# A change to a kernel

A Trainium2 kernel in raw Bass. Each change is traced through the code before it is run; then its result is given, and at the end why.

## The inputs

From the reference program:

~~~python
D_MODEL = 1024
BATCH = 1
SEQ = 256
DEPTH = 2
N_HEADS = 8
QK_NOPE_DIM = 128
QK_ROPE_DIM = 64
QK_DIM = QK_NOPE_DIM + QK_ROPE_DIM
V_HEAD_DIM = 128
Q_LORA_RANK = 384
KV_LORA_RANK = 256
ROPE_THETA = 10000.0
Q_BLOCK = 128
POOL_WINDOWS = (2, 4, 8, 16)
N_POOL_GROUPS = 4
POOL_GROUP_DIM = 128
POOL_DIM = N_POOL_GROUPS * POOL_GROUP_DIM
N_BRANCHES = 2
IN_DIM = POOL_DIM + Q_LORA_RANK + KV_LORA_RANK + QK_ROPE_DIM + N_BRANCHES * D_MODEL
SPLIT_POINTS = (POOL_DIM,
                POOL_DIM + Q_LORA_RANK,
                POOL_DIM + Q_LORA_RANK + KV_LORA_RANK,
                POOL_DIM + Q_LORA_RANK + KV_LORA_RANK + QK_ROPE_DIM)
D_FF = 2816
NORM_EPS = 1e-6
kernel_name = "macaron_gated_pool_mla_trunk"
_drawn_inputs = setup_inputs
def setup_inputs(seed: int = 0) -> dict:
    key = jax.random.key(seed)
    ks = jax.random.split(key, 24)
    f32 = jnp.float32
    def w(k, shape, fan_in):
        return jax.random.normal(k, shape, f32) * (fan_in ** -0.5)
    def gain(k, shape):
        return 1.0 + 0.02 * jax.random.normal(k, shape, f32)
    L, D = DEPTH, D_MODEL
    offsets = jax.random.randint(ks[1], (BATCH, 1), 0, 4096, dtype=jnp.int32)
    positions = offsets + jnp.arange(SEQ, dtype=jnp.int32)[None, :]
    return {
        "x": jax.random.normal(ks[0], (BATCH, SEQ, D), f32),
        "positions": positions,
        "norm_ffn1": gain(ks[2], (L, D)),
        "ffn1_up": w(ks[3], (L, D, 2 * D_FF), D),
        "ffn1_down": w(ks[4], (L, D_FF, D), D_FF),
        "norm_mix": gain(ks[5], (L, D)),
        "w_in": w(ks[6], (L, D, IN_DIM), D),
        "b_gate": 0.02 * jax.random.normal(ks[7], (L, N_BRANCHES * D), f32),
        "pool_maps": w(ks[8], (L, N_POOL_GROUPS, POOL_GROUP_DIM, POOL_GROUP_DIM), POOL_GROUP_DIM),
        "pool_scale": 1.0 + 0.1 * jax.random.normal(ks[9], (L, POOL_DIM), f32),
        "w_pool_proj": w(ks[10], (L, POOL_DIM, D), POOL_DIM),
        "q_latent_norm": gain(ks[11], (L, Q_LORA_RANK)),
        "w_uq": w(ks[12], (L, Q_LORA_RANK, N_HEADS * QK_DIM), Q_LORA_RANK),
        "kv_latent_norm": gain(ks[13], (L, KV_LORA_RANK)),
        "w_ukv": w(ks[14], (L, KV_LORA_RANK, N_HEADS * (QK_NOPE_DIM + V_HEAD_DIM)), KV_LORA_RANK),
        "w_attn_proj": w(ks[15], (L, N_HEADS * V_HEAD_DIM, D), N_HEADS * V_HEAD_DIM),
        "w_out": w(ks[16], (L, D, D), D),
        "norm_ffn2": gain(ks[17], (L, D)),
        "ffn2_up": w(ks[18], (L, D, 2 * D_FF), D),
        "ffn2_down": w(ks[19], (L, D_FF, D), D_FF),
        "final_norm": gain(ks[20], (D,)),
    }
def setup_inputs(seed=0):
    import zlib
    import numpy as np
    out = dict(_drawn_inputs(seed))
    spreads = {}
    factors = {'norm_ffn1': 4.667,
     'norm_mix': 4.07,
     'b_gate': 8.0,
     'q_latent_norm': 8.0,
     'kv_latent_norm': 8.0,
     'norm_ffn2': 5.67,
     'final_norm': 2.956}
    for name, (base, spread) in spreads.items():
        noise = np.random.default_rng([zlib.crc32(name.encode()), seed]).standard_normal(out[name].shape)
        drawn = base * np.exp(spread * noise) if base else spread * noise
        out[name] = __import__('jax').numpy.asarray(drawn.astype(out[name].dtype))
    for name, factor in factors.items():
        out[name] = (out[name] * factor).astype(out[name].dtype)
    return out
~~~

## The kernel

This version passes the check below. Parts that the changes do not touch are left out, as marked.

~~~python
import numpy as np
from contextlib import ExitStack
import concourse.bass as bass
from concourse import mybir
F32 = mybir.dt.float32
F32R = mybir.dt.float32r
I32 = mybir.dt.int32
ACT = mybir.ActivationFunctionType
ALU = mybir.AluOpType
AX = mybir.AxisListType
P = 128
S, D, DEPTH = 256, 1024, 2
TB = S // P
KD = D // P
HEADS, NOPE, ROPE, VD = 8, 128, 64, 128
QK = NOPE + ROPE
QR, KVR = 384, 256
WINDOWS = (2, 4, 8, 16)
PG = len(WINDOWS)
RAMP = max(WINDOWS)
POOL = PG * P
FF = 2816
EPS = 1e-6
THETA = 10000.0
SCALE = float(QK) ** -0.5
MASKED = -1e30
CH = 256
NCH = FF // CH
KCH = CH // P
GROUP = 2048
RING = 3
N512 = 512
PAIRS = HEADS // 2
C_POOL, C_Q, C_KV, C_GATE = 0, POOL, POOL + QR, POOL + QR + KVR + ROPE
KVW = KVR + ROPE
FFN_GROUPS = 3 * NCH
M_Q, M_KV, M_POOL, M_G0, M_G1, M_G2, M_MAPS, M_G3 = 0, 2, 4, 6, 8, 10, 12, 13
M_PAIR = 15
M_PP = M_PAIR + 2 * PAIRS
M_AP = M_PP + 2
M_WO = M_AP + 4
MIX_GROUPS = M_WO + 4
MIX0 = FFN_GROUPS
FFN2_0 = FFN_GROUPS + MIX_GROUPS
GROUPS = 2 * FFN_GROUPS + MIX_GROUPS
UPS = (NCH, 1, NCH - 1)
assert GROUPS % RING == 0 and FFN2_0 % RING == 0 and FFN_GROUPS % RING == 0
ROUND = 1.5 * 2.0 ** 23
TWO_PI = (6.28125, float(np.float32(0.0019350051879882812)), 3.0199159819344e-07)
PI_LOW = float(np.nextafter(np.float32(np.pi), np.float32(0)))
ROT_STEPS = 5 + TB + 2 * 8 + 6
QN, QRO, KN, VV = range(4)
PART_ORDER = [(p, part) for p in range(2) for part in (QN, QRO, KN, VV)]
PART_ORDER += [(2, QN), (2, QRO), (2, KN), (3, QN), (3, QRO), (2, VV), (3, KN), (3, VV)]
GU_BANK, TR_BANK = 4, 6
NORM_T_BANK = ((6, 7), (0, 2))
MERGE_T_BANK = ((6, 7), (3, 1))
def shape_constants():
    ident = np.eye(P, dtype=np.float32)
    causal = np.where(np.arange(P)[:, None] >= np.arange(P)[None, :], 0.0, MASKED).astype(np.float32)
    t = np.arange(S)
    window = np.zeros((S, PG, S), np.float32)
    inv_count = np.zeros((PG, S), np.float32)
    for g, w in enumerate(WINDOWS):
        inside = (t[:, None] <= t[None, :]) & (t[:, None] > t[None, :] - w)
        count = np.minimum(t + 1, w)
        window[:, g] = inside - np.eye(S) * count[None, :]
        inv_count[g] = np.float32(1.0) / count.astype(np.float32)
    window = np.concatenate([window[:P].reshape(P, -1), window[P:, :, P:].reshape(P, -1)], axis=1)
    half = ROPE // 2
    freq = np.float32(THETA) ** (-np.arange(0, ROPE, 2, dtype=np.float32) / np.float32(ROPE))
    freq = freq.astype(np.float32)
    quarter = np.float32(np.pi / 2)
    freq_f = np.tile(freq, 4)[:, None] * np.ones((1, S), np.float32)
    phase_f = np.repeat([quarter, quarter, 0, 0], half)[:, None] * np.ones((1, S), np.float32)
    sign_f = np.repeat([1, 1, -1, 1], half)[:, None] * np.ones((1, S), np.float32)
    freq_t = np.tile(freq, 4 * TB)[None] * np.ones((P, 1), np.float32)
    phase_t = np.tile(np.repeat([quarter, quarter, 0, 0], half), TB)[None] * np.ones((P, 1), np.float32)
    sign_t = np.tile(np.repeat([1, 1, -1, 1], half), TB)[None] * np.ones((P, 1), np.float32)
    rotary = np.stack([np.concatenate([a, b], axis=1) for a, b in
                       ((freq_f, freq_t), (phase_f, phase_t), (sign_f, sign_t))], axis=1)
    return {
        "c_ident": ident, "c_causal": causal, "c_window": window.astype(np.float32),
        "c_inv_count": np.ascontiguousarray(inv_count[None, :, :RAMP]), "c_rotary": rotary.astype(np.float32),
    }
class Event:
    def __init__(self, sem, per_layer, first=0):
        self.sem, self.per_layer, self.first = sem, per_layer, first
    def upto(self, layer, n):
        return layer * self.per_layer + (n + self.first)
def trunk(nc, x_in, positions, gains, ffn1_up, ffn1_down, w_in, b_gate, pool_maps, pool_scale,
          w_pool_proj, q_latent_norm, w_uq, kv_latent_norm, w_ukv, w_attn_proj, w_out,
          ffn2_up, ffn2_down, c_ident, c_causal, c_window, c_inv_count, c_rotary, out):
    with ExitStack() as ctx:
        def sb(name, shape, dt=F32):
            return ctx.enter_context(nc.sbuf_tensor(name, shape, dt))
        def sem(name):
            return ctx.enter_context(nc.semaphore(name))
        def event(name, per_layer, first=0):
            return Event(sem(name), per_layer, first)
# ... lines 101 to 118 left out
        gain = sb("gain", [P, D])
        lat_gain = sb("lat_gain", [P, QR + KVR])
        angle = sb("angle", [P, 2 * S])
        rot = sb("rot", [P, 2 * S])
        pscale = sb("pscale", [P, DEPTH, PG])
        stat = sb("stat", [P, 32])
        psum = ctx.enter_context(nc.psum_tensor("psum", [P, 8, N512], F32))
# ... lines 126 to 132 left out
        kvlat_s = xs[:, 1, 0:TB * 3 * P].rearrange("p (t n) -> p t n", t=TB)
        rot_a = xs[:, 1, 3 * S:3 * S + TB * ROPE].rearrange("p (t n) -> p t n", t=TB)
        rot_b = xs[:, 1, 3 * S + TB * ROPE:3 * S + 2 * TB * ROPE].rearrange("p (t n) -> p t n", t=TB)
        qlT, kvT, krT = latT[:, :, 0:3, :], latT[:, :, 3:5, :], latT[:, :, 5, :]
        rot_f = rot[:, 0:S]
        rot_t = rot[:, S:2 * S].rearrange("p (t c n) -> p t c n", t=TB, c=2)
        def pair(p, part):
            buf = (xT, pair1)[p % 2]
            return buf[:, :, 2 * part:2 * part + 2, :]
        NSQ, NMS, NRS = 0, 2, 4
        LSQ, LMS, LRS = 6, 10, 14
        SMX, SNM, SSUM, SINV = 18, 22, 26, 28
# ... lines 145 to 157 left out
        ROWS = (slice(0, S), slice(S, 2 * S), slice(2 * S, 2 * S + P), slice(2 * S + P, 3 * S))
# ... lines 159 to 171 left out
        QUARTERS = 2 * TB
# ... lines 173 to 184 left out
        hid_hi = event("hid_hi", 2 * NCH)
        hid_lo = event("hid_lo", 2 * NCH)
        y_done = event("y_done", 3 + 2 + 3)
        q_done, kv_done, xp_done = event("q_done", 1), event("kv_done", 1), event("xp_done", 1)
        lat_sq = event("lat_sq", 2 * TB)
        lat_ms = event("lat_ms", 2)
        lat_rstd, lat_scale = event("lat_rstd", 2), event("lat_scale", 2)
        lat_normed = event("lat_normed", 2)
        krot_step = event("krot_step", 4)
        lat_tr, lat_hi, lat_lo = event("lat_tr", 2 * TB), event("lat_hi", 2 * TB), event("lat_lo", 2 * TB)
        xp_hi, xp_lo = event("xp_hi", TB), event("xp_lo", TB)
        gate_done, gate_biased, gate_sig = event("gate_done", 4), event("gate_biased", 4 * TB), event("gate_sig", 4 * TB)
        pool_done, pool_scaled = event("pool_done", 1), event("pool_scaled", 2)
        pool_hi, pool_lo = event("pool_hi", 2), event("pool_lo", 2)
        part_done = event("part_done", 2 * PAIRS)
        rope_done = event("rope_done", PAIRS)
        part_hi, part_lo = event("part_hi", 4 * PAIRS), event("part_lo", 4 * PAIRS)
        score_done = event("score_done", PAIRS)
        max_done, bias_done, exp_done = event("max_done", PAIRS), event("bias_done", PAIRS), event("exp_done", PAIRS)
        inv_done, prob_done = event("inv_done", PAIRS), event("prob_done", PAIRS)
        prob_tr, prob_hi, prob_lo = event("prob_tr", PAIRS), event("prob_hi", PAIRS), event("prob_lo", PAIRS)
        pv_done, o_hi, o_lo = event("pv_done", PAIRS), event("o_hi", PAIRS), event("o_lo", PAIRS)
        a_done, a_gated = event("a_done", 2), event("a_gated", 2 * TB)
        b_done, b_gated, merged = event("b_done", 2), event("b_gated", 2 * TB), event("merged", 2 * TB)
        mrg_tr, mrg_hi, mrg_lo = event("mrg_tr", 2 * TB), event("mrg_hi", 2 * TB), event("mrg_lo", 2 * TB)
        ups, downs = (ffn1_up, ffn2_up), (ffn1_down, ffn2_down)
        def blk(t):
            return slice(t * P, (t + 1) * P)
        def flat(v, i):
            return v[:, i].rearrange("p a n -> p (a n)")
        def products(eng, L, ev, i, t, g):
            if t == 0:
                eng.wait_ge(ev.sem, ev.upto(L, i + 1))
            else:
                eng.wait_ge(w_used.sem, w_used.upto(L, g + 1))
        def quarter(s, h, t):
            return QUARTERS * (s - 1) + TB * h + t + 1
        def normed_count(s, t):
            return TB * (s - 1) + t + 1
        def half(h):
            return slice(h * N512, (h + 1) * N512)
        def part_count(p, part):
            return PART_ORDER.index((p, part)) + 1
        def y_ready(eng, L, s, h, t):
            n = TB * h + t
            if s != 2:
                g = FFN_GROUPS if s == 1 else GROUPS
                if n == 3:
                    eng.wait_ge(w_used.sem, w_used.upto(L, g))
                else:
                    eng.wait_ge(y_done.sem, y_done.upto(L, (0 if s == 1 else 5) + n + 1))
            elif t == 0:
                eng.wait_ge(y_done.sem, y_done.upto(L, 3 + h + 1))
            else:
                eng.wait_ge(w_used.sem, w_used.upto(L, MIX0 + M_WO + 2 * h + 2))
        def tr_view(bank):
            return psum[:, bank, :].rearrange("p (k n) -> p k n", k=4)
        def hid_cols(j):
            return slice(KCH * S, 2 * KCH * S) if isinstance(j, int) and j == NCH - 1 else slice(0, KCH * S)
        def gu_group(f, j):
            return f * FFN2_0 + (1 if isinstance(j, int) and j == 0 else 3 * j)
        def part_products(eng, L, p, part):
            products(eng, L, part_done, 2 * p + part // 2, part % 2, MIX0 + M_PAIR + 2 * p + part // 2)
        def banks(b):
            return psum[:, b:b + 2, :].rearrange("p b n -> p (b n)")
        def mix_source(m, L):
            def rows(w, a, k, c0, n):
                return w[L, a * P:(a + k) * P, c0:c0 + n].rearrange("(k p) n -> p k n", p=P)
# ... lines 253 to 263 left out
            if m < M_PP:
                p, kv = (m - M_PAIR) // 2, (m - M_PAIR) % 2
                return rows(w_ukv, 0, 2, p * N512, N512) if kv else rows(w_uq, 0, 3, p * 2 * QK, 2 * QK)
            if m < M_AP:
                return rows(w_pool_proj, 0, 4, (m - M_PP) * N512, N512)
            if m < M_WO:
                i = m - M_AP
                return rows(w_attn_proj, 4 * (i // 2), 4, (i % 2) * N512, N512)
            i = m - M_WO
            return rows(w_out, 4 * (i % 2), 4, (i // 2) * N512, N512)
        def split_pieces(m):
            if m is None or m < M_PAIR or m >= M_PP or (m - M_PAIR) % 2:
                n = GROUP
                if m is not None:
                    k, w = {M_Q: (4, QR), M_KV: (4, KVW), M_MAPS: (PG, P)}.get(m if m != 1 and m != 3 else m - 1, (4, N512))
                    if M_PAIR <= m < M_PP:
                        k = 2
                    n = k * w
                return [(lambda s: s[:, 0:n], lambda s: s[:, 0:n])]
            def dst(a, b):
                return lambda s: s[:, 0:3 * N512].rearrange("p (k h n) -> p k h n", k=3, n=P)[:, :, 2:4, a:b]
            def src(a, b):
                return lambda s: s[:, 0:6 * QK].rearrange("p (k h n) -> p k h n", k=3, h=2)[:, :, :, a:b]
            h = ROPE // 2
            return [(lambda s: s[:, 0:3 * N512].rearrange("p (k h n) -> p k h n", k=3, n=P)[:, :, 0:2, :], src(0, NOPE)),
                    (dst(0, 2 * h), src(NOPE, QK)),
                    (dst(2 * h, 3 * h), src(NOPE + h, QK)),
                    (dst(3 * h, 4 * h), src(NOPE, NOPE + h))]
        block = ctx.enter_context(nc.Block())
        @block.sync
        def _(sp):
            def load(L, q, r, src, dst=None):
                if dst is None:
                    k, n = src.shape[1:]
                    dst = raw[:, r, 0:k * n].rearrange("p (k n) -> p k n", k=k)
                sp.wait_ge(w_lo_done.sem, w_lo_done.upto(L, RING * q + r + 1 - RING))
                sp.sem_inc(loads_begun, 1)
                sp.dma_start(dst, src).then_inc(raw_landed[r], 16)
            def load_up(L, f, q, r, j, a):
                src = ups[f][L, a * 4 * P:(a + 1) * 4 * P, :].rearrange("(k p) (u n) -> p k u n", p=P, u=2)
                dst = raw[:, r, :].rearrange("p (k u n) -> p k u n", k=4, u=2)
                load(L, q, r, src[:, :, 0, bass.ds(j * CH, CH)], dst[:, :, 0, :])
                sp.dma_start(dst[:, :, 1, :], src[:, :, 1, bass.ds(j * CH, CH)]).then_inc(raw_landed[r], 16)
            def load_down(L, f, q, r, j):
                load(L, q, r, downs[f][L, bass.ds(j * CH, CH), :].rearrange("(k p) n -> p k n", p=P))
            def ffn(L, f):
                q0 = f * FFN2_0 // RING
                load_up(L, f, q0, 0, 0, 0)
                load_up(L, f, q0, 1, 0, 1)
                with nc.sync.Fori(1, NCH) as j:
                    load_up(L, f, q0 + j - 1, 2, j, 0)
                    load_up(L, f, q0 + j, 0, j, 1)
                    load_down(L, f, q0 + j, 1, j - 1)
                load_down(L, f, q0 + NCH - 1, 2, NCH - 1)
            with nc.sync.Fori(0, DEPTH) as L:
                ffn(L, 0)
                for m in range(MIX_GROUPS):
                    load(L, (MIX0 + m) // RING, m % RING, mix_source(m, L))
                ffn(L, 1)
            out_v = out.rearrange("b (t p) d -> p (b t) d", p=P)
            for t in range(TB):
                sp.wait_ge(out_rows, t + 1)
                sp.dma_start(out_v[:, t], xs[:, t, :]).then_inc(out_landed, 16)
            sp.wait_ge(out_landed, 16 * TB)
        @block.gpsimd
        def _(pool):
            def broadcast(dst, src, landed):
                return pool.dma_start(dst, src.to_broadcast(list(dst.shape))).then_inc(landed, 16)
            pool.memset(half_neg[:, :], -0.5).then_inc(exponent_set, 1)
            pool.memset(neg_one[:, :], -1.0).then_inc(exponent_set, 1)
            def load_tables():
                pool.wait_ge(raw_landed[1], 32)
                pool.dma_start(rotary, c_rotary).then_inc(pos_landed, 16)
                pool.dma_start(pos_row_i, positions[0:1, :].to_broadcast([P, S])).then_inc(pos_landed, 16)
                with nc.allow_non_contiguous_dma(reason="256 positions"):
                    pool.dma_start(pos_col_i[:, :], positions.rearrange("b (t p) -> p (b t)", p=P)).then_inc(pos_landed, 16)
                pool.dma_start(causal_f, c_causal).then_inc(const_landed, 16)
                pool.dma_start(window_f, c_window).then_inc(const_landed, 16)
                broadcast(inv_count[:, :], c_inv_count, const_landed)
                with nc.allow_non_contiguous_dma(reason="1024 scales"):
                    pool.dma_start(pscale[:, :, :], pool_scale.rearrange("l (g p) -> p l g", p=P)).then_inc(const_landed, 16)
            def rsqrt(dst, src, width, done):
                return pool.tensor_tensor(dst, src, half_neg[:, 0:width], ALU.pow).then_inc(done.sem, 1)
            def norm_rsqrt(L, s):
                for t in range(TB):
                    pool.wait_ge(ms_done.sem, ms_done.upto(L, TB * s + t + 1))
                    rsqrt(stat[:, NRS + t:NRS + t + 1], stat[:, NMS + t:NMS + t + 1], 1, rstd_done)
            step = [0]
            def rot_op(ins):
                step[0] += 1
                ins.then_inc(rot_step, 1)
                pool.wait_ge(rot_step, step[0])
            def scalar(dst, a, c0, op0, c1=None, op1=None):
                if op1 is None:
                    rot_op(pool.tensor_scalar(dst, a, c0, None, op0))
                else:
                    rot_op(pool.tensor_scalar(dst, a, c0, c1, op0, op1))
            def tensor(dst, a, b, op):
                rot_op(pool.tensor_tensor(dst, a, b, op))
# ... lines 363 to 386 left out
            def normalise(L, p):
                row, st = scores[:, p % 2, :], stat2[:, p % 2, :]
                pool.wait_ge(exp_done.sem, exp_done.upto(L, p + 1))
                pool.tensor_tensor(st[:, 12:16], st[:, 8:12], neg_one[:, :], ALU.pow).then_inc(inv_done.sem, 1)
                pool.wait_ge(inv_done.sem, inv_done.upto(L, p + 1))
                for cols, i, n in ((slice(0, 2 * S), 12, S), (slice(2 * S, 3 * S), 14, P)):
                    v = row[:, cols].rearrange("p (h n) -> p h n", h=2)
                    last = pool.tensor_tensor(v, v, st[:, i:i + 2].unsqueeze(2).to_broadcast([P, 2, n]), ALU.mult)
                last.then_inc(prob_done.sem, 1)
            def gained(h, t):
                pool.tensor_tensor(xs[:, t, half(h)], x[:, t, half(h)], gain[:, half(h)],
                                   ALU.mult).then_inc(normed[h].sem, 1)
            def second_half(L, s):
                pool.wait_ge(gain_landed, (L * 3 + s) * 16)
                for t in range(TB):
                    pool.wait_ge(x_ready.sem, x_ready.upto(L, quarter(s, 1, t)))
                    gained(1, t)
            def next_gain(L, s):
                for h in range(2):
                    pool.wait_ge(normed[h].sem, normed[h].upto(L, normed_count(s, TB - 1)))
                broadcast(gain[:, :], gains[bass.ds(L * 3 + s + 1, 1), :], gain_landed)
# ... lines 408 to 444 left out
        def _(act):
            def split(L, q, r, m=None, twos=0):
                per_layer = GROUPS // RING + 2 * UPS[r]
                act.wait_ge(raw_landed[r], (L * per_layer + q + 1 + twos) * 16)
                act.wait_ge(w_used.sem, w_used.upto(L, RING * q + r + 1 - RING))
                for dst, src in split_pieces(m):
                    last = act.activation(dst(w_hi[:, r, :]), src(raw[:, r, :]), ACT.Copy)
                last.then_inc(w_hi_done.sem, 1)
            def split_mix(L, m):
                if m < MIX_GROUPS:
                    split(L, (MIX0 + m) // RING, m % RING, m, UPS[m % RING])
                else:
                    r = m - MIX_GROUPS
                    split(L, FFN2_0 // RING, r, None, UPS[r] + 1)
            def high(L, after, n, dst, src, done):
                act.wait_ge(after.sem, after.upto(L, n))
                act.activation(dst, src, ACT.Copy).then_inc(done.sem, 1)
            def squares(L, s):
                for t in range(TB):
                    act.wait_ge(x_ready.sem, x_ready.upto(L, quarter(s, 1, t)))
                    if t:
                        act.wait_ge(sq_done.sem, sq_done.upto(L, TB * s + t))
                    act.activation(square_junk, x[:, t, :], ACT.Square,
                                   accum_out=stat[:, NSQ + t:NSQ + t + 1]).then_inc(sq_done.sem, 1)
            def norm(L, s, h):
                for t in range(TB):
                    high(L, norm_tr, quarter(s, h, t), xT[:, 0, 4 * h:4 * h + 4, blk(t)],
                         tr_view(NORM_T_BANK[h][t]), norm_hi)
            def rstd(t):
                return stat[:, NRS + t:NRS + t + 1]
            def silu(L, f, j):
                if isinstance(j, int) and j == 0:
                    act.wait_ge(rstd_done.sem, rstd_done.upto(L, 2 * TB * f + TB))
                for t in range(TB):
                    products(act, L, gu_done, f * NCH + j, t, gu_group(f, j))
                    act.activation(silu_sb[:, t, :], psum[:, GU_BANK + t, 0:CH], ACT.Silu,
                                   scale=rstd(t)).then_inc(silu_done.sem, 1)
            def hidden(L, f, j):
                high(L, hid_tr, f * NCH + j + 1, small_T[:, 0, hid_cols(j)], psum[:, TR_BANK, :], hid_hi)
# ... lines 484 to 502 left out
            def operands(L, p, which):
                for part in which:
                    src = psum[:, 2 + part, :]
                    if part == QRO:
                        high(L, rope_done, p + 1, flat(pair(p, part), 0), src, part_hi)
                        continue
                    if part == VV and p >= 2:
                        act.wait_ge(pv_done.sem, pv_done.upto(L, p - 1))
                    part_products(act, L, p, part)
                    act.activation(flat(pair(p, part), 0), src, ACT.Copy).then_inc(part_hi.sem, 1)
            def softmax(L, p):
                row = scores[:, p % 2, :]
                st = stat2[:, p % 2, :]
                act.wait_ge(bias_done.sem, bias_done.upto(L, p + 1))
                for i, (cols, bank) in enumerate(zip(ROWS, (6, 6, 7, 7))):
                    n = cols.stop - cols.start
                    src = psum[:, bank, (i % 2) * n:(i % 2 + 1) * n]
                    last = act.activation(row[:, cols], src, ACT.Exp, scale=SCALE,
                                          bias=st[:, 4 + i:5 + i], accum_out=st[:, 8 + i:9 + i])
                last.then_inc(exp_done.sem, 1)
            def probs(L, p):
                high(L, prob_tr, p + 1, small_T[:, 0, 0:3 * S], banks(0)[:, 0:3 * S], prob_hi)
            def heads_out(L, p):
                high(L, pv_done, p + 1, flat(oT[:, :, 2 * p:2 * p + 2, :], 0), psum[:, 0, :], o_hi)
            def gate(L, c):
                for t in range(TB):
                    g = gates[:, t, c * N512:(c + 1) * N512]
                    act.wait_ge(gate_biased.sem, gate_biased.upto(L, TB * c + t + 1))
                    act.activation(g, g, ACT.Sigmoid).then_inc(gate_sig.sem, 1)
            def latent_squares(L, i):
                done, m, bank, dst, n = ((q_done, M_Q, 4, qlat_s, QR), (kv_done, M_KV, 2, kvlat_s, KVR))[i]
                for t in range(TB):
                    products(act, L, done, 0, t, MIX0 + m + 1)
                    act.wait_ge(rstd_done.sem, rstd_done.upto(L, TB + t + 1))
                    c = LSQ + 2 * i + t
                    act.activation(dst[:, t, 0:n], psum[:, bank + t, 0:n], ACT.Square, scale=rstd(t),
                                   accum_out=stat[:, c:c + 1]).then_inc(lat_sq.sem, 1)
            def latent(L, i):
                for t in range(TB):
                    high(L, lat_tr, 2 * i + t + 1, latT[:, 0, 3 * i:3 * i + 3, blk(t)],
                         psum[:, (4, 2)[i] + t, 0:3 * P].rearrange("p (k n) -> p k n", k=3), lat_hi)
# ... lines 544 to 618 left out
            def merge_norm(L, h):
                for t in range(TB):
                    high(L, mrg_tr, TB * h + t + 1, xT[:, 0, 4 * h:4 * h + 4, blk(t)],
                         tr_view(MERGE_T_BANK[h][t]), mrg_hi)
            act.dma_start(ident[:, :], c_ident).then_inc(ident_landed, 16)
            act.dma_start(x[:, 0, :], x_in[0, blk(0), :]).then_inc(x_landed[0], 16)
            act.dma_start(gain[:, :], gains[0:1, :].to_broadcast([P, D])).then_inc(gain0_landed, 16)
            act.dma_start(x[:, 1, :], x_in[0, blk(1), :]).then_inc(x_landed[1], 16)
            act.wait_ge(exponent_set, 1)
# ... lines 628 to 649 left out
        def _(dve):
            def mul_add(dst, a, c, b):
                return dve.scalar_tensor_tensor(out=dst, in0=a, scalar=c, in1=b, op0=ALU.mult, op1=ALU.add)
            def times(dst, a, b):
                return dve.tensor_tensor(dst, a, b, ALU.mult)
            def minus(dst, a, b):
                return dve.tensor_tensor(dst, a, b, ALU.subtract)
            def split(L, q, r, m=None):
                dve.wait_ge(w_hi_done.sem, w_hi_done.upto(L, RING * q + r + 1))
                for dst, src in split_pieces(m):
                    last = minus(dst(w_lo[:, r, :]), src(raw[:, r, :]), dst(w_hi[:, r, :].bitcast(F32)))
                last.then_inc(w_lo_done.sem, 1)
            def split_mix(L, m):
                if m < MIX_GROUPS:
                    split(L, (MIX0 + m) // RING, m % RING, m)
                else:
                    split(L, FFN2_0 // RING, m - MIX_GROUPS)
            def low(L, high_done, n, dst, src, hi, done):
                dve.wait_ge(high_done.sem, high_done.upto(L, n))
                minus(dst, src, hi.bitcast(F32)).then_inc(done.sem, 1)
            def update(L, s, h, t):
                y_ready(dve, L, s, h, t)
                bank = 2 * t + h
                mul_add(x[:, t, half(h)], psum[:, bank, :], 1.0 if s == 2 else 0.5,
                        x[:, t, half(h)]).then_inc(x_ready.sem, 1)
                if h == 0:
                    dve.wait_ge(x_ready.sem, x_ready.upto(L, quarter(s, h, t)))
                    gained(t)
            def gained(t):
                times(xs[:, t, half(0)], x[:, t, half(0)], gain[:, half(0)]).then_inc(normed[0].sem, 1)
            def mean_squares(L, s):
                for t in range(TB):
                    dve.wait_ge(sq_done.sem, sq_done.upto(L, TB * s + t + 1))
                    dve.tensor_scalar(stat[:, NMS + t:NMS + t + 1], stat[:, NSQ + t:NSQ + t + 1], 1.0 / D, EPS,
                                      ALU.mult, ALU.add).then_inc(ms_done.sem, 1)
            def norm_low(L, s, h, t):
                low(L, norm_hi, quarter(s, h, t), xT[:, 1, 4 * h:4 * h + 4, blk(t)],
                    tr_view(NORM_T_BANK[h][t]), xT[:, 0, 4 * h:4 * h + 4, blk(t)], norm_lo)
            def rstd(t):
                return stat[:, NRS + t:NRS + t + 1]
# ... lines 690 to 716 left out
            def hidden_product(L, f, j):
                for t in range(TB):
                    n = (f * NCH + j) * TB + t + 1
                    dve.wait_ge(silu_done.sem, silu_done.upto(L, n))
                    dve.scalar_tensor_tensor(out=act_sb[:, t, :], in0=psum[:, GU_BANK + t, CH:2 * CH], scalar=rstd(t),
                                             in1=silu_sb[:, t, :], op0=ALU.mult, op1=ALU.mult).then_inc(act_done.sem, 1)
            def hidden(L, f, j):
                low(L, hid_hi, f * NCH + j + 1, small_T[:, 1, hid_cols(j)], psum[:, TR_BANK, :],
                    small_T[:, 0, hid_cols(j)], hid_lo)
# ... lines 726 to 743 left out
            def gate(L, c):
                for t in range(TB):
                    g = gates[:, t, c * N512:(c + 1) * N512]
                    dve.wait_ge(bias_landed, (L + 1) * 16 * TB)
                    products(dve, L, gate_done, c, t, MIX0 + (M_G0, M_G1, M_G2, M_G3)[c] + 1)
                    mul_add(g, psum[:, t, :], rstd(t), g).then_inc(gate_biased.sem, 1)
            def latent_norm(L, i):
                bank, dst, n, g0 = ((4, qlat_s, QR, 0), (2, kvlat_s, KVR, QR))[i]
                dve.wait_ge(lat_scale.sem, lat_scale.upto(L, i + 1))
                dve.wait_ge(latg_landed, (L + 1) * 32)
                for t in range(TB):
                    c = LRS + 2 * i + t
                    last = dve.scalar_tensor_tensor(out=dst[:, t, 0:n], in0=psum[:, bank + t, 0:n],
                                                    scalar=stat[:, c:c + 1], in1=lat_gain[:, g0:g0 + n],
                                                    op0=ALU.mult, op1=ALU.mult)
                last.then_inc(lat_normed.sem, 1)
            def latent_mean_squares(L, i):
                n = (QR, KVR)[i]
                dve.wait_ge(lat_sq.sem, lat_sq.upto(L, 2 * i + 2))
                dve.tensor_scalar(stat[:, LMS + 2 * i:LMS + 2 * i + 2], stat[:, LSQ + 2 * i:LSQ + 2 * i + 2],
                                  1.0 / n, EPS, ALU.mult, ALU.add).then_inc(lat_ms.sem, 1)
            def rotate_key(L):
                h = ROPE // 2
                k = kvlat_s[:, :, KVR:KVR + ROPE]
                for t in range(TB):
                    last = dve.tensor_scalar(k[:, t, :], psum[:, 2 + t, KVR:KVR + ROPE], rstd(t), None, ALU.mult)
                last.then_inc(krot_step.sem, 1)
                dve.wait_ge(krot_step.sem, krot_step.upto(L, 1))
                dve.wait_ge(rotary_ready.sem, rotary_ready.upto(L, 1))
                times(rot_a, k, rot_t[:, :, 0, :])
                times(rot_b[:, :, 0:h], k[:, :, h:], rot_t[:, :, 1, 0:h])
                times(rot_b[:, :, h:], k[:, :, 0:h], rot_t[:, :, 1, h:]).then_inc(krot_step.sem, 1)
                dve.wait_ge(krot_step.sem, krot_step.upto(L, 2))
                for i in range(2):
                    dve.tensor_tensor(kvlat_s[:, :, KVR + i * ROPE:KVR + (i + 1) * ROPE], rot_a, rot_b,
                                      ALU.add).then_inc(krot_step.sem, 1)
            def latent(L, i):
                for t in range(TB):
                    low(L, lat_hi, 2 * i + t + 1, latT[:, 1, 3 * i:3 * i + 3, blk(t)],
                        psum[:, (4, 2)[i] + t, 0:3 * P].rearrange("p (k n) -> p k n", k=3),
                        latT[:, 0, 3 * i:3 * i + 3, blk(t)], lat_lo)
            def pool_scale_rows(L, i):
                products(dve, L, pool_done, 0, i, MIX0 + M_MAPS)
                src = banks(6)
                if i == 0:
                    sums, means = (v.rearrange("p (g n) -> p g n", g=PG) for v in (src, tmp))
                    times(means[:, :, 0:RAMP], sums[:, :, 0:RAMP], inv_count[:, :, :])
                    last = times(means[:, :, RAMP:], sums[:, :, RAMP:],
                                 inv_count[:, :, RAMP - 1:RAMP].to_broadcast([P, PG, S - RAMP]))
                else:
                    scale = pscale[:, bass.ds(L, 1), :].rearrange("p l g -> p (l g)")
                    last = dve.tensor_tensor(tmp.rearrange("p (g n) -> p g n", g=PG),
                                             src.rearrange("p (g n) -> p g n", g=PG),
                                             scale.unsqueeze(2).to_broadcast([P, PG, S]), ALU.mult)
                last.then_inc(pool_scaled.sem, 1)
            def pool_low(L, i):
                dst = (poolT, mixT)[i]
                low(L, pool_hi, i + 1, flat(dst, 1), tmp, flat(dst, 0), pool_lo)
            def operands(L, p, which):
                for part in which:
                    src = psum[:, 2 + part, :]
                    if part == QRO:
                        part_products(dve, L, p, part)
                        both = src.rearrange("p (h n) -> p h n", h=2)
                        times(both, both, rot_f.unsqueeze(1).to_broadcast([P, 2, S])).then_inc(rope_done.sem, 1)
                    low(L, part_hi, part_count(p, part), flat(pair(p, part), 1), src, flat(pair(p, part), 0), part_lo)
            def maxima(L, p):
                st = stat2[:, p % 2, :]
                two = lambda v: v.rearrange("p (h n) -> p h n", h=2)
                dve.wait_ge(score_done.sem, score_done.upto(L, p + 1))
                dve.tensor_reduce(st[:, 0:2], two(psum[:, 6, :]), AX.X, ALU.max)
                dve.tensor_reduce(st[:, 2:4], two(psum[:, 7, 0:S]), AX.X, ALU.max).then_inc(max_done.sem, 1)
                dve.wait_ge(max_done.sem, max_done.upto(L, p + 1))
                dve.tensor_scalar(st[:, 4:8], st[:, 0:4], -SCALE, None, ALU.mult).then_inc(bias_done.sem, 1)
            def probs(L, p):
                low(L, prob_hi, p + 1, small_T[:, 1, 0:3 * S], banks(0)[:, 0:3 * S], small_T[:, 0, 0:3 * S], prob_lo)
            def heads_out(L, p):
                o = oT[:, :, 2 * p:2 * p + 2, :]
                low(L, o_hi, p + 1, flat(o, 1), psum[:, 0, :], flat(o, 0), o_lo)
            def gate_a(L, n):
                for t in range(TB):
                    g = gates[:, t, n * N512:(n + 1) * N512]
                    products(dve, L, a_done, n, t, MIX0 + M_PP + n)
                    times(g, g, psum[:, 2 + 2 * n + t, :]).then_inc(a_gated.sem, 1)
            def gate_b(L, n):
                for t in range(TB):
                    cols = slice(n * N512, (n + 1) * N512)
                    products(dve, L, b_done, n, t, MIX0 + M_AP + 2 + n)
                    times(xs[:, t, cols], gates[:, t, D + n * N512:D + (n + 1) * N512],
                          psum[:, 2 + 2 * n + t, :]).then_inc(b_gated.sem, 1)
                    dve.wait_ge(b_gated.sem, b_gated.upto(L, TB * n + t + 1))
                    dve.tensor_tensor(xs[:, t, cols], xs[:, t, cols], gates[:, t, cols], ALU.add).then_inc(merged.sem, 1)
            def merge_low(L, h, t):
                low(L, mrg_hi, TB * h + t + 1, xT[:, 1, 4 * h:4 * h + 4, blk(t)],
                    tr_view(MERGE_T_BANK[h][t]), xT[:, 0, 4 * h:4 * h + 4, blk(t)], mrg_lo)
# ... lines 839 to 952 left out
        def _(pe):
            def passes(dst, a_hi, a_lo, b_hi, b_lo, first, last):
                nc.tensor.matmul(dst, a_hi, b_hi, start=first, stop=False)
                nc.tensor.matmul(dst, a_hi, b_lo, start=False, stop=False)
                return nc.tensor.matmul(dst, a_lo, b_hi, start=False, stop=last)
            def wait(ev, L, n):
                pe.wait_ge(ev.sem, ev.upto(L, n))
            def weights(L, q, r):
                wait(w_lo_done, L, RING * q + r + 1)
                return w_hi[:, r, :], w_lo[:, r, :]
            def mix_weights(L, m):
                return weights(L, (MIX0 + m) // RING, m % RING)
            def tiles(dst, src, count, done=None):
                for k in range(count):
                    last = nc.tensor.transpose(dst[:, k * P:(k + 1) * P], src[:, k * P:(k + 1) * P], ident[:, :])
                if done is not None:
                    last.then_inc(done.sem, 1)
                return last
            def turn_norm(L, s, h, t):
                wait(normed[h], L, normed_count(s, t))
                tiles(psum[:, NORM_T_BANK[h][t], :], xs[:, t, half(h)], 4, norm_tr)
            def turn_merged(L, h, t):
                wait(merged, L, TB * h + t + 1)
                tiles(psum[:, MERGE_T_BANK[h][t], :], xs[:, t, half(h)], 4, mrg_tr)
# ... lines 977 to 991 left out
            def first_product(L, s, w0, w1, width, bank, done, halfway=None):
                def first_half(t):
                    if t == 1:
                        turn_norm(L, s, 1, 0)
                    wait(norm_lo, L, quarter(s, 0, t))
                w = w0()
                project(w, width, bank, 0, xT, 2, before=first_half, halfway=halfway)
                turn_norm(L, s, 1, 1)
                w = w1()
                project(w, width, bank, 1, xT, 2, done, before=lambda t: wait(norm_lo, L, quarter(s, 1, t)))
            def turn_hidden(L, f, j):
                for t in range(TB):
                    wait(act_done, L, (f * NCH + j) * TB + t + 1)
                    for k in range(KCH):
                        last = nc.tensor.transpose(psum[:, TR_BANK, k * S + t * P:k * S + (t + 1) * P],
                                                   act_sb[:, t, k * P:(k + 1) * P], ident[:, :])
                last.then_inc(hid_tr.sem, 1)
            def down(L, f, q, r, j, between=None):
# ... lines 1010 to 1014 left out
                for i, (t, n) in enumerate(order):
                    if i and between is not None:
                        between(i)
                    for k in range(KCH):
                        cols = slice(k * D + n * N512, k * D + (n + 1) * N512)
                        tile = slice(at + k * S + t * P, at + k * S + (t + 1) * P)
                        last = passes(psum[:, 2 * t + n, :], small_T[:, 0, tile], small_T[:, 1, tile],
                                      hi[:, cols], lo[:, cols], first=(first and k == 0),
                                      last=(final and k == KCH - 1))
                    if final and i < 3:
                        last.then_inc(y_done.sem, 1)
                last.then_inc(w_used.sem, 1)
            def ffn(L, f):
                q0 = f * FFN2_0 // RING
                gu = (GU_BANK, GU_BANK + 1)
                if f == 0:
                    def first_weights():
                        wait(w_lo_half, L, 1)
                        return w_hi[:, 0, :], w_lo[:, 0, :]
                    first_product(L, 0, first_weights, lambda: weights(L, 0, 1), N512, gu, gu_done,
                                  halfway=lambda: weights(L, 0, 0))
                else:
                    first_product(L, 2, lambda: weights(L, q0, 0), lambda: weights(L, q0, 1), N512, gu, gu_done)
                def chunk(j, between=None):
                    w = weights(L, q0 + j - 1, 2)
                    project(w, N512, gu, 0, xT, 2,
                            before=lambda t: wait(act_done, L, (f * NCH + j - 1) * TB + t + 1))
                    turn_hidden(L, f, j - 1)
                    project(weights(L, q0 + j, 0), N512, gu, 1, xT, 2, gu_done)
                    down(L, f, q0 + j, 1, j - 1, between)
                def turn_last(i):
                    if i == 2:
                        turn_hidden(L, f, NCH - 1)
                def turn_next(i):
                    if i == 3:
                        turn_norm(L, 2 * f + 1, 0, 0)
                chunk(1)
                with nc.tensor.Fori(2, NCH - 1) as j:
                    chunk(j)
                chunk(NCH - 1, turn_last)
                down(L, f, q0 + NCH - 1, 2, NCH - 1, turn_next)
                turn_norm(L, 2 * f + 1, 0, 1)
            def free(L, p, part):
                if p:
                    wait(part_lo, L, part_count(p - 1, part))
            def pair_queries(L, p):
                hi, lo = mix_weights(L, M_PAIR + 2 * p)
                for part, tile0 in ((QN, 0), (QRO, 2)):
                    free(L, p, part)
                    for i in range(2):
                        for k in range(3):
                            cols = slice(k * N512 + (tile0 + i) * P, k * N512 + (tile0 + i + 1) * P)
                            last = passes(psum[:, 2 + part, i * S:(i + 1) * S], hi[:, cols], lo[:, cols],
                                          qlT[:, 0, k, :], qlT[:, 1, k, :], first=(k == 0), last=(k == 2))
                    if part == QN:
                        last.then_inc(part_done.sem, 1)
                last.then_inc(w_used.sem, 1)
            def pair_keys(L, p):
                hi, lo = mix_weights(L, M_PAIR + 2 * p + 1)
                free(L, p, KN)
                for i in range(2):
                    for k in range(2):
                        cols = slice(k * N512 + i * 2 * P, k * N512 + i * 2 * P + P)
                        last = passes(psum[:, 2 + KN, i * S:(i + 1) * S], hi[:, cols], lo[:, cols],
                                      kvT[:, 0, k, :], kvT[:, 1, k, :], first=(k == 0), last=(k == 1))
                last.then_inc(part_done.sem, 1)
                free(L, p, VV)
                def values(w, k):
                    return w[:, k * N512:(k + 1) * N512].rearrange("p (h c n) -> p h c n", h=2, c=2)[:, :, 1, :]
# ... lines 1084 to 1089 left out
            def pair_scores(L, p):
# ... lines 1091 to 1093 left out
                else:
                    wait(pool_scaled, L, 2)
                q, qr, k = pair(p, QN), pair(p, QRO), pair(p, KN)
                for t, bank, n in ((1, 6, S), (0, 7, P)):
                    for i in range(2):
# ... lines 1099 to 1105 left out
            def turn_probs(L, p):
                wait(prob_done, L, p + 1)
                if p:
                    wait(o_lo, L, p)
                row = scores[:, p % 2, :]
                for i in range(2):
                    for dst, src in ((psum[:, 0, i * S:i * S + P], 2 * S + i * P),
                                     (psum[:, 0, i * S + P:(i + 1) * S], i * S),
                                     (psum[:, 1, i * P:(i + 1) * P], i * S + P)):
                        last = nc.tensor.transpose(dst, row[:, src:src + P], ident[:, :])
                last.then_inc(prob_tr.sem, 1)
            def pair_values(L, p):
                wait(prob_lo, L, p + 1)
                wait(part_lo, L, part_count(p, VV))
                v = pair(p, VV)
                for i in range(2):
                    c = slice(i * P, (i + 1) * P)
                    passes(psum[:, 0, i * S:(i + 1) * S], v[:, 0, 0, c], v[:, 1, 0, c],
                           small_T[:, 0, i * S:(i + 1) * S], small_T[:, 1, i * S:(i + 1) * S], first=True, last=False)
                    late = slice(2 * S + i * P, 2 * S + (i + 1) * P)
                    last = passes(psum[:, 0, i * S + P:(i + 1) * S], v[:, 0, 1, c], v[:, 1, 1, c],
                                  small_T[:, 0, late], small_T[:, 1, late], first=False, last=True)
                last.then_inc(pv_done.sem, 1)
            def latent(L, i):
                bank, src = ((4, qlat_s), (2, kvlat_s))[i]
                wait(lat_normed, L, i + 1)
                if i:
                    wait(krot_step, L, 4)
                for t in range(TB):
                    tiles(psum[:, bank + t, :], src[:, t, :], 3, lat_tr)
            def window_sums(L):
                wait(xp_lo, L, TB)
                for g in range(PG):
                    dst = psum[:, 6 + g // 2, (g % 2) * S:(g % 2 + 1) * S]
                    c = slice(g * P, (g + 1) * P)
                    early, late = window[:, g * S:(g + 1) * S], window[:, PG * S + g * P:PG * S + (g + 1) * P]
                    for i in range(2):
                        nc.tensor.matmul(dst, xpt[:, i, 0, c], early, start=(i == 0), stop=False)
                    for i in range(2):
                        last = nc.tensor.matmul(dst[:, P:], xpt[:, i, 1, c], late, start=False, stop=(i == 1))
                last.then_inc(pool_done.sem, 1)
            def pool_mix(L):
                hi, lo = mix_weights(L, M_MAPS)
                wait(pool_lo, L, 1)
                for g in range(PG):
                    c = slice(g * P, (g + 1) * P)
                    last = passes(psum[:, 6 + g // 2, (g % 2) * S:(g % 2 + 1) * S], hi[:, c], lo[:, c],
                                  poolT[:, 0, g, :], poolT[:, 1, g, :], first=True, last=True)
                last.then_inc(w_used.sem, 1)
            def gate(L, c, m):
                def free(t):
                    if c:
                        wait(gate_biased, L, TB * (c - 1) + t + 1)
                project(mix_weights(L, m), N512, (0, 1), 0, xT, 2, before=free)
                project(mix_weights(L, m + 1), N512, (0, 1), 1, xT, 2, gate_done)
            def mixer(L):
# ... lines 1162 to 1191 left out
                w = mix_weights(L, M_PP)
                wait(part_lo, L, part_count(3, QRO))
                wait(pool_lo, L, 2)
                project(w, N512, (2, 3), 0, mixT, 1, a_done, before=lambda t: pair_values(L, 1) if t else None)
# ... lines 1196 to 1209 left out
                w = mix_weights(L, M_AP + 2)
                wait(o_lo, L, PAIRS)
                project(w, N512, (2, 3), 1, oT, 2, b_done)
                project(mix_weights(L, M_AP + 3), N512, (4, 5), 1, oT, 2, b_done,
                        before=lambda t: turn_merged(L, 0, 0) if t else None)
                turn_merged(L, 0, 1)
                def merged_first(t):
                    if t:
                        turn_merged(L, 1, 0)
                    wait(mrg_lo, L, t + 1)
# ... lines 1220 to 1222 left out
                w = mix_weights(L, M_WO + 1)
                project(w, N512, (0, 2), 1, xT, 2, y_done, before=lambda t: wait(mrg_lo, L, TB + t + 1))
                project(mix_weights(L, M_WO + 2), N512, (1, 3), 0, xT, 2)
                project(mix_weights(L, M_WO + 3), N512, (1, 3), 1, xT, 2, y_done,
# ... lines 1227 to 1236 left out
_CONSTANTS = ("c_ident", "c_causal", "c_window", "c_inv_count", "c_rotary")
_INS = ("ffn1_up", "ffn1_down", "w_in", "b_gate", "pool_maps", "pool_scale", "w_pool_proj", "q_latent_norm",
        "w_uq", "kv_latent_norm", "w_ukv", "w_attn_proj", "w_out", "ffn2_up", "ffn2_down")
def kernel(**inputs):
# ... lines 1241 to 1248 left out
    args = [nc.dram_tensor(name + "_dram", arrays[name].shape, mybir.dt.from_np(arrays[name].dtype),
                           kind="ExternalInput").ap() for name in names]
    out = nc.dram_tensor("out_dram", arrays["x"].shape, F32, kind="ExternalOutput").ap()
# ... lines 1252 to 1255 left out
~~~

## The check

Each version is built for the chip and then run in the instruction-level simulator with its race detector on. The run must end, and the outputs must be finite and agree with the reference within bounds. A version can fail by a data race, a semaphore race, a deadlock, NaN or inf, wrong values, a read of memory that it has not written, or a refusal by the build. The simulator fills memory that was never written with NaN and refuses most reads of bytes that still belong to an earlier tile.

## Change 1, to the kernel above

~~~diff
--- before.py
+++ after.py
@@ -33,6 +33,7 @@
 PAIRS = HEADS // 2
 C_POOL, C_Q, C_KV, C_GATE = 0, POOL, POOL + QR, POOL + QR + KVR + ROPE
 KVW = KVR + ROPE
+QW = 2 * QK
 FFN_GROUPS = 3 * NCH
 M_Q, M_KV, M_POOL, M_G0, M_G1, M_G2, M_MAPS, M_G3 = 0, 2, 4, 6, 8, 10, 12, 13
 M_PAIR = 15
@@ -73,7 +74,7 @@
     quarter = np.float32(np.pi / 2)
     freq_f = np.tile(freq, 4)[:, None] * np.ones((1, S), np.float32)
     phase_f = np.repeat([quarter, quarter, 0, 0], half)[:, None] * np.ones((1, S), np.float32)
-    sign_f = np.repeat([1, 1, -1, 1], half)[:, None] * np.ones((1, S), np.float32)
+    sign_f = np.repeat([1, 1, 1, -1], half)[:, None] * np.ones((1, S), np.float32)
     freq_t = np.tile(freq, 4 * TB)[None] * np.ones((P, 1), np.float32)
     phase_t = np.tile(np.repeat([quarter, quarter, 0, 0], half), TB)[None] * np.ones((P, 1), np.float32)
     sign_t = np.tile(np.repeat([1, 1, -1, 1], half), TB)[None] * np.ones((P, 1), np.float32)
@@ -280,15 +281,12 @@
                         k = 2
                     n = k * w
                 return [(lambda s: s[:, 0:n], lambda s: s[:, 0:n])]
-            def dst(a, b):
-                return lambda s: s[:, 0:3 * N512].rearrange("p (k h n) -> p k h n", k=3, n=P)[:, :, 2:4, a:b]
             def src(a, b):
                 return lambda s: s[:, 0:6 * QK].rearrange("p (k h n) -> p k h n", k=3, h=2)[:, :, :, a:b]
-            h = ROPE // 2
-            return [(lambda s: s[:, 0:3 * N512].rearrange("p (k h n) -> p k h n", k=3, n=P)[:, :, 0:2, :], src(0, NOPE)),
-                    (dst(0, 2 * h), src(NOPE, QK)),
-                    (dst(2 * h, 3 * h), src(NOPE + h, QK)),
-                    (dst(3 * h, 4 * h), src(NOPE, NOPE + h))]
+            def dst(a, n):
+                return lambda s: s[:, 0:3 * QW].rearrange("p (k n) -> p k n", k=3)[:, :, a:a + 2 * n].rearrange(
+                    "p k (h n) -> p k h n", h=2)
+            return [(dst(0, NOPE), src(0, NOPE)), (dst(2 * NOPE, ROPE), src(NOPE, QK))]
         block = ctx.enter_context(nc.Block())
         @block.sync
         def _(sp):
@@ -774,9 +772,12 @@
                 times(rot_b[:, :, 0:h], k[:, :, h:], rot_t[:, :, 1, 0:h])
                 times(rot_b[:, :, h:], k[:, :, 0:h], rot_t[:, :, 1, h:]).then_inc(krot_step.sem, 1)
                 dve.wait_ge(krot_step.sem, krot_step.upto(L, 2))
+                dve.tensor_tensor(k, rot_a, rot_b, ALU.add).then_inc(krot_step.sem, 1)
                 for i in range(2):
-                    dve.tensor_tensor(kvlat_s[:, :, KVR + i * ROPE:KVR + (i + 1) * ROPE], rot_a, rot_b,
-                                      ALU.add).then_inc(krot_step.sem, 1)
+                    c = KVR + ROPE + i * h
+                    last = dve.tensor_tensor(kvlat_s[:, :, c:c + h], rot_a[:, :, (1 - i) * h:(2 - i) * h],
+                                             rot_b[:, :, (1 - i) * h:(2 - i) * h], ALU.add)
+                last.then_inc(krot_step.sem, 1)
             def latent(L, i):
                 for t in range(TB):
                     low(L, lat_hi, 2 * i + t + 1, latT[:, 1, 3 * i:3 * i + 3, blk(t)],
@@ -804,8 +805,11 @@
                     src = psum[:, 2 + part, :]
                     if part == QRO:
                         part_products(dve, L, p, part)
-                        both = src.rearrange("p (h n) -> p h n", h=2)
-                        times(both, both, rot_f.unsqueeze(1).to_broadcast([P, 2, S])).then_inc(rope_done.sem, 1)
+                        h0, h1, cos, sin = slice(0, ROPE), slice(ROPE, P), rot_f[0:ROPE, :], rot_f[ROPE:P, :]
+                        times(src[h0, S:2 * S], src[h1, 0:S], cos)
+                        times(src[h1, S:2 * S], src[h1, 0:S], sin)
+                        times(src[h1, 0:S], src[h0, 0:S], sin)
+                        times(src[h0, 0:S], src[h0, 0:S], cos).then_inc(rope_done.sem, 1)
                     low(L, part_hi, part_count(p, part), flat(pair(p, part), 1), src, flat(pair(p, part), 0), part_lo)
             def maxima(L, p):
                 st = stat2[:, p % 2, :]
@@ -1059,11 +1063,11 @@
                     wait(part_lo, L, part_count(p - 1, part))
             def pair_queries(L, p):
                 hi, lo = mix_weights(L, M_PAIR + 2 * p)
-                for part, tile0 in ((QN, 0), (QRO, 2)):
+                for part, tile0, count in ((QN, 0, 2), (QRO, 2, 1)):
                     free(L, p, part)
-                    for i in range(2):
+                    for i in range(count):
                         for k in range(3):
-                            cols = slice(k * N512 + (tile0 + i) * P, k * N512 + (tile0 + i + 1) * P)
+                            cols = slice(k * QW + (tile0 + i) * P, k * QW + (tile0 + i + 1) * P)
                             last = passes(psum[:, 2 + part, i * S:(i + 1) * S], hi[:, cols], lo[:, cols],
                                           qlT[:, 0, k, :], qlT[:, 1, k, :], first=(k == 0), last=(k == 2))
                     if part == QN:
~~~

### Trace

1. The hunks, in order.
- `QW = 2 * QK` = 384: new stride of the query weights in `w_hi`/`w_lo`.
- `sign_f` becomes `[1, 1, 1, -1]` per 32 partitions; feeds `rot_f`.
- `split_pieces` for query groups: two pieces instead of four, layout `k * QW`; ScalarE writes `w_hi`, VectorE `w_lo`.
- `rotate_key`: one add into `k`, two half-adds into `kvlat_s` columns 320 to 384; semaphore `krot_step`.
- VectorE `operands`, part QRO: four multiplies on PSUM bank 3 with `rot_f` slices; `rope_done`.
- `pair_queries`: QRO makes one tile, not two; columns use `QW`.

2. Weight layout. `dst(0, NOPE)` covers columns 0:256 of each k block as (h=2, n=128); `dst(256, ROPE)` covers 256:384 as (h=2, n=64). The sources `src(0, 128)` and `src(128, 192)` have shapes [P,3,2,128] and [P,3,2,64], which match. `3 * QW` = 1152 is below `GROUP` = 2048. In `pair_queries`, QN reads k*384 + 0:128 and 128:256. QRO reads k*384 + 256:384, which for k=2 is 1024:1152, the last written column. Both splits still increment on `last`. The two removed pieces carried no waits. Every column read is written first.

3. QRO matmul. With `count` = 1 only `psum[:, 3, 0:256]` is written: partitions 0-63 hold head 0's rope part (x1, x2), partitions 64-127 head 1's. `first=(k == 0)` opens the group. `last.then_inc(w_used.sem, 1)` sits on the k=2 matmul, and VectorE waits through `part_products(dve, L, p, 1)`, t = 1, on `w_used` up to `MIX0 + M_PAIR + 2p + 1`. For p=0, L=0 that is `upto(0, 33 + 15 + 1)`, unchanged. The old code wrote columns 256:512 by matmul; who writes them now? Multiply 1 writes partitions 0-63 and multiply 2 writes 64-127 of those columns, before `rope_done`. The `high` and `low` reads of the whole bank find written bytes.

4. Rotation algebra. `phase_f` gives cos on partitions 0-63 and sin on 64-127. The new sign gives +sin on 64-95 and -sin on 96-127. For one head the column after the multiplies is [x1·cos, x2·cos, x1·sin, -x2·sin]. The key in `kvlat_s` is [k1', k2'] in columns 256:320. For i=0, c=320, the source is half 32:64, so k2'. For i=1, c=352, the source is half 0:32, so k1'. The dot product is k1'(x1·cos - x2·sin) + k2'(x2·cos + x1·sin), the rotated score. `sign_t` is unchanged and `rot_b` gives -k2·sin, then k1·sin. The arithmetic is right if the multiplies run in order.

5. Legality of the multiplies. Each has one PSUM input, one SBUF input and an fp32 PSUM output. The Trainium skill, "PSUM — Partial Sum Buffer", allows VectorE one tensor input from PSUM and 4-byte writes. Start partitions: multiply 1 reads PSUM 64, SBUF 0, writes 0; multiply 3 reads PSUM 0, SBUF 64, writes 64. The Trainium skill, "VectorE: DVE Perf Modes", says the back end compares start partitions among SBUF inputs, and each multiply has a single SBUF input, so that refusal is not reached. All starts are multiples of 32. On a 64-partition output starting elsewhere than its input the Trainium skill does not say; this stays a small open risk of refusal.

6. Neighbours on VectorE, bank 3, first trip L=0, p=0. The four lines:
- 1: reads `src[h1, 0:S]`, writes `src[h0, S:2 * S]`.
- 2: reads `src[h1, 0:S]`, writes `src[h1, S:2 * S]`.
- 3: reads `src[h0, 0:S]`, writes `src[h1, 0:S]`.
- 4: reads and writes `src[h0, 0:S]`.

Does any read bytes that an earlier one wrote? Multiply 3 reads h0, 0:256, which 1 and 2 do not write; 4 reads the same untouched region. No read-after-write exists. Does any write bytes that an earlier one reads? Multiply 3 overwrites h1, 0:256, the input of 1 and 2. Multiply 4 overwrites h0, 0:256, the input of 3. No `then_inc` or `wait_ge` stands between them: the only increment is `rope_done` on multiply 4. The old code had one in-place instruction, so these pairs are new.

7. Is queue order enough for those pairs? The VectorE page cited above describes the drain after each op as a start-to-start gap, not a visibility fence, and says an instruction that is not held starts earlier. By its model, 3 and 4 are held, since their start quadrants differ from the previous instruction's (3 reads PSUM quadrant 0 after quadrant 2; 4 writes quadrant 0 after 2). That is a model of the chip, not a semaphore edge. The measured hazard there is read-after-write; the strict FIFO queue fixes issue order. The kernel orders such same-engine pairs explicitly elsewhere: `squares` waits on `sq_done` before rewriting `square_junk`, a write-after-write on ScalarE. In `rotate_key`, `wait_ge(krot_step, upto(L, 2))` precedes overwriting `k`. Here the write-after-read on PSUM has no such line. It is met on every schedule at p=0.

8. `rotate_key` counts. Increments: scale (1), third multiply (2), add into `k` (3), last half-add (4). That equals `event("krot_step", 4)`, and TensorE waits for 4; in L=1 the values are 5 to 8. The add into `k` (256:320) overwrites what the multiplies read, closed by the wait for 2. The half-adds write 320:352 and 352:384, disjoint from `k`, and read `rot_a`/`rot_b` behind the same wait. The i=0 half-add has no increment of its own; the count of 4 comes from its successor, the same form as `last.then_inc` throughout. All SBUF inputs start at partition 0. Nothing fails in this hunk.

9. Reuse of bank 3 over pairs. For p=1 and p=3, `free(L, p, QRO)` waits on `part_lo` up to `part_count(p - 1, QRO)`: 2 for p=1, 10 for p=3. TensorE writes only after the last reader. VectorE's writes to 256:512 follow `w_used`, which follows that wait. ScalarE reads after `rope_done` p+1; VectorE's `low` reads after `part_hi`. No two engines meet on the bank. For p=0 the freeing of bank 3 lies in `mixer`, which is left out, as are the lines of `pair_scores` and `rotary_angles` that use the tiles.

10. Weighing. Layout, counts and algebra hold, so values, deadlock and unwritten reads are not expected. The riskiest new access is multiply 3's write to `psum[64:128, 3, 0:256]` while multiplies 1 and 2 read it, followed by multiply 4 against 3. No printed line closes either pair. A refusal over the shifted partitions would come earlier but has no stated rule behind it. If the detector accepts queue order for a same-engine write-after-read, the version passes. The forecast is a data race on bank 3 at the first pair.

Verdict before the run: it fails with a data race (chance of passing: 36 in 100).

### Result

The version failed with a data race.

~~~text
RaceCondition: Single-core race (core 0)
WRITE(psum) without proper synchronization with prior op READ(psum) which is DVE instruction #141, but this WRITE is only synchronized with DVE instructions through #136.
Prior Instruction I-2022 : DVE TensorTensor out=[dt.float32@psum_set+263936:[[4096, 64], [1, 256]]] in=[dt.float32@psum_set+263680:[[4096, 64], [1, 256]], dt.float32@rot_set+32768:[[512, 64], [1, 256]]] op=AluOpType.mult 
Current Instruction I-2023 : DVE TensorTensor out=[dt.float32@psum_set+263680:[[4096, 64], [1, 256]]] in=[dt.float32@psum_set+1536:[[4096, 64], [1, 256]], dt.float32@rot_set+32768:[[512, 64], [1, 256]]] op=AluOpType.mult 
~~~

## Trying a fix

Step 6 found this fault. I-2022 (#141) is multiply 2, reading 263680, partition 64 of bank 3. I-2023 is multiply 3, overwriting those bytes while synchronized only through #136. Multiply 4 repeats the slip against multiply 3's input, so both pairs get a counted wait.

~~~diff
--- before.py
+++ after.py
@@ -200,4 +200,5 @@
         part_done = event("part_done", 2 * PAIRS)
         rope_done = event("rope_done", PAIRS)
+        rope_step = event("rope_step", 2 * PAIRS)
         part_hi, part_lo = event("part_hi", 4 * PAIRS), event("part_lo", 4 * PAIRS)
         score_done = event("score_done", PAIRS)
@@ -808,6 +809,8 @@
                         h0, h1, cos, sin = slice(0, ROPE), slice(ROPE, P), rot_f[0:ROPE, :], rot_f[ROPE:P, :]
                         times(src[h0, S:2 * S], src[h1, 0:S], cos)
-                        times(src[h1, S:2 * S], src[h1, 0:S], sin)
-                        times(src[h1, 0:S], src[h0, 0:S], sin)
+                        times(src[h1, S:2 * S], src[h1, 0:S], sin).then_inc(rope_step.sem, 1)
+                        dve.wait_ge(rope_step.sem, rope_step.upto(L, 2 * p + 1))
+                        times(src[h1, 0:S], src[h0, 0:S], sin).then_inc(rope_step.sem, 1)
+                        dve.wait_ge(rope_step.sem, rope_step.upto(L, 2 * p + 2))
                         times(src[h0, 0:S], src[h0, 0:S], cos).then_inc(rope_done.sem, 1)
                     low(L, part_hi, part_count(p, part), flat(pair(p, part), 1), src, flat(pair(p, part), 0), part_lo)
~~~

Multiply 2's increment also covers multiply 1, so the first wait closes the reads before multiply 3; the second closes multiply 3's read before multiply 4. Two increments per pair match `2 * PAIRS`, and each wait follows its own increment, so no deadlock arises. `rope_done` keeps its count. The remaining risk is a later fault that the race hid, in left-out lines or in the rotated values; the printed algebra holds. Chance of passing: 88 in 100.

The patched version passed the check.

The pass confirms that the two waits close the reported pair in the simulator and that no second failure showed there; the patched version was not run on a chip. The patch cures the fault, since each wait orders an overwrite after the read before it. It gives up no part of the change. Neither wait was tested alone.

## Why change 1 failed

The rule comes from the message: as it puts it, a VectorE write needs proper synchronization with an earlier VectorE instruction's read of its bytes. Before the change, one in-place multiply read and wrote the region, so no such pair existed.

By the model in the Trainium skill, "VectorE: DVE Perf Modes", the third and fourth multiplies change start quadrant and are held until earlier Vector instructions finish, so only the checker would object; that model has no vendor source.

The trace in hindsight. Steps 6 and 7 decided it, and they hold: they named the third multiply overwriting the input of the second with no wait.

The result settles step 10's doubt for the reported pair: the detector did not accept VectorE's queue order for multiply 3's write after multiply 2's read. It settles step 5's doubt for the build, which accepted the shifted partitions. The second pair named, fourth multiply against third, is closed in the patched version by the second wait; its failure alone was not run. The patch leaves layout, signs and `rotate_key` alone, and the pass bears out steps 2, 4 and 8 in the simulator. Step 9 left p=0 to `mixer`, and the algebra of step 4 also rests on left-out lines, those that build `rot_f` and those of `pair_scores`; the pass found no fault in them.

To carry over. When several instructions on the same engine in raw Bass share a region, as when one in-place instruction becomes several, list the region each reads and writes, and check that any instruction overwriting an earlier one's input is ordered after that reader by an explicit drain between them or by a semaphore wait, on the reader itself or on a later instruction that completes after it, as multiply 2's increment covered multiply 1; the race detector did not take VectorE's queue order as either.
